# A change to a kernel

A Trainium2 kernel in raw Bass. Each change is traced through the code before it is run; then its result is given, and at the end why.

## The inputs

From the reference program:

~~~python
D_MODEL = 2048
BATCH = 1
SEQ = 256
DEPTH = 1
GRID_W = 64
CTX_LEN = 256
EPS = 1e-6
RWKV_HEADS = 16
RWKV_HEAD = 64
RWKV_DIM = RWKV_HEADS * RWKV_HEAD
DECAY_LORA = 96
AAA_LORA = 96
GATE_LORA = 256
N_DIR = 2
DECAY_SCALE = math.exp(-0.5)
LNX_EPS = 64e-5
MLA_HEADS = 16
Q_LORA = 512
KV_LORA = 512
QK_NOPE = 128
QK_ROPE = 64
V_HEAD = 128
ROPE_THETA = 10000.0
ATTN_SCALE = (QK_NOPE + QK_ROPE) ** -0.5
Q_BLOCK = 128
D_FF = 5632
CONV_W = 3
N_BRANCH = 2
RWKV_IN = 3 * RWKV_DIM + N_DIR * DECAY_LORA + N_DIR * AAA_LORA + GATE_LORA
MLA_IN = Q_LORA + KV_LORA + QK_ROPE
GATE_IN = N_BRANCH * D_MODEL
D_IN = RWKV_IN + MLA_IN + GATE_IN
RWKV_SPLITS = [RWKV_DIM, 2 * RWKV_DIM, 3 * RWKV_DIM,
               3 * RWKV_DIM + N_DIR * DECAY_LORA,
               3 * RWKV_DIM + N_DIR * (DECAY_LORA + AAA_LORA)]
DEPTH_2 = 2
D_POOL = D_MODEL // 2
D_ATTN = D_MODEL // 2
D_MIX = D_POOL + D_ATTN
POOL_WINDOWS = (2, 4, 8, 16)
N_POOL_GROUPS = len(POOL_WINDOWS)
O_POOL_V = 0
def setup_inputs(seed=0):
    out = dict(first_inputs(seed))
    for name, value in second_inputs(seed + 1).items():
        if name != "x":
            out[name + "_2"] = value
    return out
def setup_inputs(seed=0):
    import zlib
    import numpy as np
    out = dict(_drawn_inputs(seed))
    spreads = {}
    factors = {'norm_mix_pre': 4.66,
     'norm_mix_post': 8.0,
     'norm_ffn_pre': 6.715,
     'norm_ffn_post': 8.0,
     'rwkv_k_k': 46.211,
     'rwkv_k_a': 6.018,
     'rwkv_lnx_w': 38.494,
     'rwkv_lnx_b': 37.079,
     'mla_q_norm': 8.0,
     'mla_kv_norm': 8.0,
     'gate_b': 8.0,
     'ffn_conv_b': 8.0,
     'norm_w_2': 4.159,
     'pool_scale_2': 6.495,
     'q_norm_w_2': 8.0,
     'k_norm_w_2': 8.0,
     'lambda_q1_2': 3.711,
     'lambda_k1_2': 23.709,
     'lambda_k2_2': 7.969,
     'subln_w_2': 42.324}
    for name, (base, spread) in spreads.items():
        noise = np.random.default_rng([zlib.crc32(name.encode()), seed]).standard_normal(out[name].shape)
        drawn = base * np.exp(spread * noise) if base else spread * noise
        out[name] = __import__('jax').numpy.asarray(drawn.astype(out[name].dtype))
    for name, factor in factors.items():
        out[name] = (out[name] * factor).astype(out[name].dtype)
    return out
~~~

## The kernel

This version passes the check below. Parts that the changes do not touch are left out, as marked.

~~~python
from contextlib import ExitStack
import numpy as np
import concourse.bass as bass
from concourse import mybir
F32 = mybir.dt.float32
F32R = mybir.dt.float32r
ACT = mybir.ActivationFunctionType
ALU = mybir.AluOpType
AX = mybir.AxisListType
P = 128
D = 2048
DC = D // P
TOK = 256
T2 = 2 * TOK
N = 512
EPS = 1e-6
RW = 1024
LORA = 96
# ... lines 19 to 30 left out
LA = 3
ADA_RAW = 3
ADA_HEAD = 8
HALF = D // 2
PHASES = [("ckv", 1, 16, 4, 3), ("kpe", 1, 16, 1, 0), ("cq", 1, 16, 4, 3), ("mla", 8, 8, 7, 7),
          ("kv", 4, 16, 4, 3), ("r", 2, 16, 4, 3), ("lora", 1, 16, 4, 3), ("gl", 1, 16, 2, 1),
# ... lines 37 to 41 left out
def _bases():
    chunk, block, done = {}, {}, {}
    c = b = d = 0
    for name, n, nc_, nb, nd in PHASES:
        chunk[name], block[name], done[name] = c, b, d
        c, b, d = c + n * nc_, b + n * nb, d + n * nd
# ... lines 48 to 58 stand in the diff
       ("subln", 2), ("lambda", 8)]
VOFF, _o = {}, 0
for _n, _w in VEC:
# ... lines 62 to 129 left out
def head_constants():
    c = np.zeros((P, HCOLS), np.float32)
    half, row = np.arange(P) // 64, np.arange(P) % 32
    for i, n in enumerate("qk"):
# ... lines 134 to 138 left out
def at(labels, label, it=0, base=0):
    return base + it * len(labels) + labels.index(label) + 1
class Own:
    def __init__(self, eng, sem):
        self.eng, self.sem, self.n = eng, sem, 0
# ... lines 144 to 147 left out
def build(nc, A, out):
    ctx = ExitStack()
    with ctx:
        def sem(name):
            return ctx.enter_context(nc.semaphore(name))
        SBUF0 = 16512
        def sb(name, shape, kb, dt=F32):
            return nc.alloc_sbuf_tensor_at(name, shape, dt, offset=SBUF0 + int(kb * 1024))
        psum = ctx.enter_context(nc.psum_tensor("psum", [P, 8, 512], F32))
        PS = [psum[:, i, :] for i in range(8)]
        raw = sb("raw", [P, RAW, 2, N], 0)
        whi = sb("whi", [P, HL, N], 16, F32R)
        wlo = sb("wlo", [P, HL, N], 24, F32R)
        ada_raw = [sb(f"ada_raw{i}", [P, 2, N], kb) for i, kb in enumerate((32, 36, 60.5))]
        red_raw = [sb(f"red_raw{i}", [P, HALF], 32 + 4 * i) for i in range(2)]
        ada_head = sb("ada_head", [P, 8, 2, N], 70 + 64)
# ... lines 164 to 176 left out
        D0 = 70
# ... lines 178 to 200 left out
        qraw = sb("qraw", [P, TOK], D0 + 116)
        qpad = [sb("qpad0", [P, 2, TOK], D0 + 117), sb("qpad1", [P, 2, TOK], 62.5)]
        prob = sb("prob", [P, 4, T2], D0 + 119)
# ... lines 204 to 209 stand in the diff
        junk_e = sb("junk_e", [P, 2, HALF], D0 + 125)
        cond_l = sb("cond_l", [P, 2, D], D0 + 121.75)
        junk_l = sb("junk_l", [P, 2, HALF], D0 + 113.75)
        wl = sb("wl", [P, 2, T2], D0 + 64)
        al = sb("al", [P, 2, T2], D0 + 68)
        gl = sb("gl", [P, 2, TOK], D0 + 72)
# ... lines 216 to 293 left out
        v2 = sb("v2", [P, 4, N], D0 + 112)
# ... lines 295 to 308 left out
        def C(name, a=0, b=None):
            w = dict(CONST)[name]
            return con[:, COFF[name] + a:COFF[name] + (w if b is None else b)]
# ... lines 312 to 324 left out
        w_used = sem("w_used")
        blk_done = sem("blk_done")
        blk_free = sem("blk_free")
        ada_in = [sem(f"ada_in{i}") for i in range(ADA_RAW)]
# ... lines 329 to 335 left out
        red_done = sem("red_done")
# ... lines 337 to 357 left out
        MLA_DVE = ["q", "nmx0", "nmx1", "pn0", "pn1", "nmx2", "nmx3", "pn2", "pn3", "o0", "o1"]
        MLA_ACT = ["exp0", "exp1", "exp2", "exp3", "pT0", "pT1", "pT2", "pT3"]
# ... lines 360 to 365 stand in the diff
        v_in = sem("v_in")
        rw_in2 = sem("rw_in2")
# ... lines 368 to 372 left out
        def scan_steps(*more):
            return [f"Z{d}{i}" for i in range(1, 7) for d in range(2)] + list(more)
# ... lines 375 to 426 left out
        def units_at(l, k, step):
            return [u for u, first in enumerate(STARTS[l]) if first + LAG[l][step] == k]
# ... lines 429 to 458 left out
        def like(buf, dst):
            return buf.rearrange("p (s t) -> p s t", t=TOK) if len(dst.shape) == 3 else buf
        rkv = nc.dram_tensor("rkv", (24, P, T2), F32, kind="Internal").ap()
# ... lines 462 to 466 left out
        def _(sp):
            def seg(view, c0, lc0, nch):
                for r in range(nch // 2):
                    lc = lc0 + 2 * r
                    src = view(r)
# ... lines 472 to 475 left out
                    sp.dma_start(raw[:, slot, :, 0:src.shape[2]], src).then_inc(raw_in[slot], 16)
            def cols(w, col, n=N, r0=0):
# ... lines 478 to 481 left out
            def ada_group(g):
                col = (g + 4) % ADA_HEAD * N
                for kh in range(8):
# ... lines 485 to 487 left out
                    sp.dma_start(ada_head[:, kh, :, :], A["w_ada"][256 * kh:256 * kh + 256, col:col + N].rearrange("(a p) n -> p a n", p=P)).then_inc(ada_hin[kh], 16)
            for g in range(4):
                ada_group(g)
            for r0, r1, g in ((0, 2, 4), (2, 4, 5), (4, 6, 6), (6, 8, 7)):
                seg(cols(w_in, MLA0 + 512, N, r0), C0["ckv"], 2 * r0, 2 * (r1 - r0))
# ... lines 493 to 496 left out
            with sp.Fori(0, 8) as it:
                cu, cq_ = sp.snap(it * N), sp.snap(it * 384)
                seg(cols(A["w_ukv"], cu), C0["mla"] + it * 8, 0, 4)
                seg(cols(A["w_uq"], cq_, 384), C0["mla"] + it * 8, 4, 4)
            with sp.Fori(0, 4) as it:
                col = sp.snap(it * N + RW)
                seg(cols(w_in, col), C0["kv"] + it * 16, 0, 16)
            with sp.Fori(0, 2) as it:
                col = sp.snap(it * N)
                seg(cols(w_in, col), C0["r"] + it * 16, 0, 16)
            seg(cols(w_in, 3 * RW), C0["lora"], 0, 16)
            seg(cols(w_in, 3 * RW + 4 * LORA, 256), C0["gl"], 0, 16)
            with sp.Fori(0, 8) as it:
                col = sp.snap(it * N + GATE0)
                seg(cols(w_in, col), C0["gate"] + it * 16, 0, 16)
            for name, w in (("rproj", "w_rwkv_proj"), ("mproj", "w_mla_proj"), ("wout", "w_out")):
                n = 8 if name == "rproj" else 16
                with sp.Fori(0, 4) as it:
                    col = sp.snap(it * N)
                    seg(cols(A[w], col), C0[name] + it * n, 0, n)
            def down(row0, row1, c0, lc0):
                for n in range(4):
                    seg(lambda r: A["w_down"][bass.ds((row0, row1)[r], 256), n * N:n * N + N].rearrange("(a p) n -> p a n", p=P),
# ... lines 520 to 522 left out
            with sp.Fori(0, 10) as it:
                c = C0["ffn"] + it * 48
                col, r0, r1 = sp.snap(it * N + N), sp.snap(it * N), sp.snap(it * N + 256)
# ... lines 526 to 528 left out
            down(10 * N, 10 * N + 256, C0["ffn1"], 0)
            for l in range(2):
                w = A["w_in_2"][l]
                def pairs(name, col0):
                    with sp.Fori(0, 2) as it:
                        col = sp.snap(it * N + col0)
                        seg(cols(w, col), C0[f"{name}{l}"] + it * 16, 0, 16)
                def heads(it):
                    for i, col in enumerate((2048, 3072, 4096)):
                        seg(cols(w, it * N + col), C0[f"qkv{'ab'[it]}{l}"], 16 * i, 16)
# ... lines 539 to 543 left out
                with sp.Fori(0, 4) as it:
                    col = sp.snap(it * N)
# ... lines 546 to 551 left out
        def _(pool):
            for i in range(4):
                pool.dma_start(xT[:, 4 * i:4 * i + 4, :], A["xT"][:, 4 * i:4 * i + 4, :]).then_inc(xT_in[i], 16)
            def reduce_in(n0, n1):
                for m in range(n0 // 2, n1 // 2):
                    if m >= 2:
                        pool.wait_ge(red_done, 2 * m - 2)
                    pool.dma_start(red_raw[m % 2][:, :], A["w_adaT"][m // 2 * P:m // 2 * P + P, m % 2 * HALF:m % 2 * HALF + HALF]).then_inc(red_in[m % 2], 16)
            def ada_half(w, col, it, j, kh):
                c = 8 * j + kh
                if not isinstance(it, int) or it > 0 or c >= ADA_RAW:
                    pool.wait_ge(ada_used, 24 * it + c - ADA_RAW + 1 + 8 * ADA_HEAD)
                if not isinstance(it, int):
                    pool.sem_inc(pool_gate, 1)
                pool.dma_start(ada_raw[c % ADA_RAW][:, :, :], A[w][256 * kh:256 * kh + 256, bass.ds(col, N)].rearrange("(a p) n -> p a n", p=P)).then_inc(ada_in[c % ADA_RAW], 16)
            pool.wait_ge(mla_dve, 8 * len(MLA_DVE))
            pool.dma_start(o_keep, oT[:, :, :]).then_inc(o_saved, 16)
            pool.dma_start(cond_e[:, :, :], A["cond"]).then_inc(cond_in, 16)
            pool.sem_inc(sh_free, 1)
            reduce_in(0, 4)
            n_red = 4
            for it in range(4):
                if it == 1:
                    pool.wait_ge(cond_ready, 2)
                    pool.dma_start(cond_keep, cond_e[:, :, :]).then_inc(cond_st, 16)
                more = (RED_KV0 if it == 0 else RED_KV)
                reduce_in(n_red, n_red + more)
                n_red += more
                for m in range(4):
                    pool.wait_ge(sh_done, it * 4 + m + 2)
                    pool.dma_start(rkv[it * 4 + 8 + m, :, :], sh_out[:, m, :]).then_inc(sh_st[m], 16)
                for m in range(4):
                    pool.wait_ge(sh_st[m], it * 16 + 16)
                pool.sem_inc(sh_free, 1)
            for it in range(2):
                reduce_in(n_red, n_red + RED_R)
                n_red += RED_R
                for m in range(4):
                    pool.wait_ge(sh_done, it * 4 + 16 + m + 2)
                    pool.dma_start(rkv[it * 4 + m, :, TOK:T2], sh_out[:, m, 0:TOK]).then_inc(sh_st[m], 16)
                for m in range(4):
                    pool.wait_ge(sh_st[m], it * 16 + 80)
# ... lines 594 to 604 stand in the diff
            def lora_in(f0):
                pool.dma_start(lw2[0:LORA, 0:2, :], A["w2"][:, :, bass.ds(f0, P)]).then_inc(rw_in, 16)
                pool.dma_start(lw2[0:LORA, 2:4, :], A["a2"][:, :, bass.ds(f0, P)]).then_inc(rw_in, 16)
            def receptance_in(r0):
                pool.dma_start(r_t[:, :], rkv[bass.ds(r0, 1), :, TOK:T2].rearrange("o p t -> p (o t)")).then_inc(rw_in, 16)
            def values_in(v0):
                pool.dma_start(v_t[:, :], rkv[bass.ds(v0, 1), :, :].rearrange("o p t -> p (o t)")).then_inc(v_in, 16)
            keys_in(8, 0)
# ... lines 613 to 618 stand in the diff
                cols_ = [snap(it * 2 * N + ADA_HEAD * N), snap(it * 2 * N + ADA_HEAD * N + N), snap(it * N)]
                next_ = snap(it * 2 * N + ADA_HEAD * N + 2 * N)
                pool.wait_ge(rw_dve, it * len(RW_DVE) + len(FIRST_DVE))
                pool.sem_inc(pool_gate, 1)
                def group(j, *khs):
                    for kh in khs:
                        ada_half(("w_ada", "w_ada", "w_ada_2")[j], cols_[j], it, j, kh)
# ... lines 626 to 637 left out
                pool.sem_inc(pool_gate, 1)
                if not last:
                    values_in(v1)
                group(2, *range(3, 8))
                if not last:
                    for kh in range(ADA_RAW):
                        ada_half("w_ada", next_, it + 1, 0, kh)
# ... lines 645 to 655 left out
            pool.wait_ge(ada_used, 8 * (ADA_HEAD + 24))
            pool.wait_ge(w_used, C0["gate"] + 8)
            reduce_in(RED_EARLY, RED_EARLY + 4 + 2 * RED_GATE)
            pool.wait_ge(cond_in2, 16)
            pool.dma_start(oT[:, :, :], o_keep).then_inc(o_in, 16)
            reduce_in(RED_EARLY + 4 + 2 * RED_GATE, RED_EARLY + 7 * RED_GATE + 4)
# ... lines 662 to 665 left out
            reduce_in(RED_EARLY + 7 * RED_GATE + 4, RED_ALL)
            pool.wait_ge(u_lo, 44)
            pool.wait_ge(red_done, RED_ALL)
# ... lines 669 to 672 left out
            for l in range(2):
# ... lines 674 to 686 left out
                else:
                    for i in range(2):
                        pool.wait_ge(w_used, C0["out1"] + 16 * i)
# ... lines 690 to 692 left out
        def _(pe):
            def ada_mm(kh, src):
                for kk in range(2):
                    for nh in range(2):
                        t = 32 * (2 * kk + nh)
                        mm = pe.matmul(PS[4][t:t + 32, 0:256], sc[:, 2 * kh + kk, :], src[:, kk, nh * 256:nh * 256 + 256],
                                       start=(kh == 0), stop=(kh == 7), tile_position=(0, t))
                mm.then_inc(ada_used, 1)
            def ada_half(it, j, kh):
                c = 8 * j + kh
                pe.wait_ge(ada_in[c % ADA_RAW], it * 128 + (c // ADA_RAW + 1) * 16)
                if kh == 0:
                    pe.wait_ge(mod_ready, it * 3 + ADA_HEAD + j)
                ada_mm(kh, ada_raw[c % ADA_RAW])
            def ada_final(g, cond):
                pe.wait_ge(ada_out, g + 1)
                for m in range(4):
                    mm = pe.matmul(PS[4][:, 256 + 2 * m:258 + 2 * m], ada_sb[:, (m % 2) * P:(m % 2) * P + P],
                                   C("sel", 4 * cond + 2 * (m // 2), 4 * cond + 2 * (m // 2) + 2), start=True, stop=True)
                mm.then_inc(ada_fin, 1)
            def seg(c0, lc0, nch, b0, nblk, product, each=True, ready=None, between=None, parts=None, back=0):
                for k in range(nch):
# ... lines 715 to 720 left out
                    for m in range(nblk):
# ... lines 722 to 725 left out
                        pairs, dst, first = product(m, k, slot)
# ... lines 727 to 731 left out
                    mm.then_inc(w_used, 1)
                    if between:
                        between(k)
            def rows(xhi, xlo, T, bank=0):
                def product(m, k, slot):
                    wh, wl = whi[:, slot, m * P:m * P + P], wlo[:, slot, m * P:m * P + P]
# ... lines 738 to 742 left out
            def total(n, j, of, src, bank=5, squares=None):
# ... lines 744 to 747 left out
                pe.matmul(PS[bank][:, 0:src.shape[-1]], ones, src, start=(j == 0), stop=(j == of - 1)).then_inc(n_mm, 1)
# ... lines 749 to 764 left out
            def shifts(k):
                if k % 4 == 0 and k < 12:
                    head_group(5 + k // 4)
                if k % 4 == 1 and k < 12:
                    head_final(5 + k // 4)
# ... lines 770 to 776 left out
            seg(C0["ckv"], 0, 16, 0, 4, h2, each=False, ready=0, between=shifts)
            pe.wait_ge(mod_ready, ADA_HEAD)
# ... lines 779 to 782 left out
            def ukv(m, k, slot):
                if m < 2:
                    wh, wl = whi[:, slot, m * P:m * P + P], wlo[:, slot, m * P:m * P + P]
                    return [(wh, ckvhi[:, k, :]), (wh, ckvlo[:, k, :]), (wl, ckvhi[:, k, :])], PS[m][:, :], True
                t = m - 2
                wh, wl = whi[:, slot, 256:512], wlo[:, slot, 256:512]
                xh, xl = ckvhi[:, k, t * P:t * P + P], ckvlo[:, k, t * P:t * P + P]
                return [(xh, wh), (xh, wl), (xl, wh)], PS[2 + t // 2][:, (t % 2) * 256:(t % 2) * 256 + 256], t % 2 == 0
# ... lines 791 to 855 left out
            def first_free(m):
                pe.wait_ge(blk_free, B0["kv"] + min(m - 2, 0))
            seg(C0["kv"], 0, 16, B0["kv"], 4, h2, each=first_free, between=lambda k: attention(7, k))
            for it in range(1, 4):
                seg(C0["kv"] + it * 16, 0, 16, B0["kv"] + it * 4, 4, h2)
            for it in range(2):
                seg(C0["r"] + it * 16, 0, 16, B0["r"] + it * 4, 4, h1)
            def lora(m, k, slot):
                wh, wl_ = whi[:, slot, m * LORA:m * LORA + P], wlo[:, slot, m * LORA:m * LORA + P]
                return [(wh, hhi[:, :, k, :]), (wh, hlo[:, :, k, :]), (wl_, hhi[:, :, k, :])], PS[m][:, :], True
# ... lines 866 to 873 stand in the diff
            ch = lambda c: slice(c * CH, c * CH + CH)
            def key_norms(done, ready):
                ready()
# ... lines 877 to 879 left out
            def lora_rows(done, step, ready):
                ready()
                j = ("w0", "w1", "a0", "a1").index(step)
                done(pe.matmul(PS[5 + j % 2][:, :], lw2[0:LORA, j, :], (wl if j < 2 else al)[0:LORA, j % 2, :], start=True, stop=True), step)
# ... lines 884 to 889 left out
            def chunk_pairs(done, d):
# ... lines 891 to 894 left out
                done(mm, f"al{d}")
# ... lines 896 to 909 left out
            for it in range(8):
# ... lines 911 to 917 left out
                def ada(j, *khs):
                    for kh in khs:
                        ada_half(it, j, kh)
                def from_keys(d):
# ... lines 922 to 924 left out
                    for b in range(2):
                        for i, l in enumerate((b_s[d], k_s[d])):
# ... lines 927 to 930 left out
                def turn(src, label):
                    for b in range(4):
                        mm = pe.transpose(PS[7][:, blk(b)], src[:, blk(b)], ident)
# ... lines 934 to 1054 left out
                ada_final(it * 3 + ADA_HEAD, 0)
# ... lines 1056 to 1080 left out
                ada_final(it * 3 + ADA_HEAD + 1, 0)
                act_at("a1")
                done(pe.matmul(PS[6][:, 0:TOK], bones, bonus[:, :], start=True, stop=True), "bon")
                level_xy(1, 5)
# ... lines 1085 to 1090 stand in the diff
                solve(0)
                ada(2, 1)
                solve(1)
# ... lines 1094 to 1106 left out
                for i in range(1, 7):
# ... lines 1108 to 1116 left out
                    if i == 6:
                        ada_final(it * 3 + ADA_HEAD + 2, 1)
# ... lines 1119 to 1160 left out
            def down(c0, lc0, g, gate_b=None):
                pe.wait_ge(u_lo, g * 4 + 4)
                free = [False, gate_b is not None and (lambda m: pe.wait_ge(blk_free, gate_b + m + 1)),
# ... lines 1164 to 1311 left out
        def _(act):
            own = Own(act, act_own)
            def hi(c0, lcs, width=N):
                for lc in lcs:
                    c = c0 + lc
                    if lc % 2 == 0:
                        act.wait_ge(raw_in[(lc // 2) % RAW], 2 * c0 + 16 * (lc // 8 + 1))
                    if not isinstance(c, int) or c >= HL:
                        act.wait_ge(w_used, c - HL + 1)
                    act.activation(whi[:, lc % HL, 0:width], raw[:, (lc // 2) % RAW, lc % 2, 0:width], ACT.Copy).then_inc(w_hi, 1)
            def ada_take(g):
                act.wait_ge(ada_used, g * 8 + 8)
                act.activation(ada_sb[:, :], PS[4][:, 0:256], ACT.Copy).then_inc(ada_out, 1)
            def block_done(c_end, d0, m, nblk):
                if m < nblk - 1:
                    act.wait_ge(blk_done, d0 + m + 1)
                else:
                    act.wait_ge(w_used, c_end)
            na, nf, nt = [0], [0], [0]
            def square(n, j, src, dst):
                if j >= 2:
                    act.wait_ge(n_mm, M0[n] + j - 1)
                act.activation(dst, src, ACT.Square).then_inc(n_sq, 1)
            def root(n, dst, bank, width, steps=None):
                act.wait_ge(n_mm, M0[n + 1] if steps is None else M0[n] + steps)
                act.activation(dst, PS[bank][:, 0:dst.shape[-1]], ACT.Sqrt, bias=C("eps", 0, 1), scale=1.0 / width).then_inc(n_std, 1)
            def split(n, T, buf, dst):
                for k in range(n):
                    act.wait_ge(n_f32, nf[0] + 1)
                    act.activation(dst(k), like(buf[:, 1 + na[0] % 2, 0:T], dst(k)), ACT.Copy).then_inc(n_hi, 1)
                    na[0] += 1
                    nf[0] += 1
            def shifted_split(T, buf, shift, dst, after, width=N, then=None):
                for k in range(DC):
# ... lines 1346 to 1358 left out
                    act.activation(dst(k), like(f, dst(k)), ACT.Copy).then_inc(n_hi, 1)
# ... lines 1360 to 1384 left out
            for m in range(4):
                block_done(c + 16, D1["ckv"], m, 4)
                act.activation(ckv[:, m, :], PS[m][:, :], ACT.Copy).then_inc(blk_free, 1)
# ... lines 1388 to 1390 left out
            act.wait_ge(w_used, c + 16)
            act.activation(kpe[:, :], PS[4][:, :], ACT.Copy).then_inc(blk_free, 1)
# ... lines 1393 to 1402 left out
            for m in range(4):
                block_done(c + 16, D1["cq"], m, 4)
                act.activation(cq[:, m, :], PS[m][:, 0:TOK], ACT.Copy).then_inc(blk_free, 1)
# ... lines 1406 to 1414 left out
            def turned(a, u):
                act.wait_ge(mla_pe, at(MLA_PE, f"T{u}", a))
                act.activation((probT, probT2)[u // 2][:, :, (u % 2) * P:(u % 2) * P + P],
                               PS[6][:, :].rearrange("p (k q) -> p k q", q=P), ACT.Copy).then_inc(mla_act, 1)
            for it in range(8):
                c = C0["mla"] + it * 8
                d0 = D1["mla"] + it * 7
# ... lines 1422 to 1434 left out
                for m, dst in enumerate((k_sb[it % 2][:, 0, :], k_sb[it % 2][:, 1, :], v_sb[it % 2][:, 0:2, :], v_sb[it % 2][:, 2:4, :])):
                    if m == 3:
                        act.wait_ge(w_used, c + 4)
                    else:
                        act.wait_ge(blk_done, d0 + (1, 2, 4)[m])
                    act.activation(dst, PS[m][:, :], ACT.Copy).then_inc(blk_free, 1)
# ... lines 1441 to 1450 left out
                for m, dst in enumerate((qn[it % 2][:, 0, :], qn[it % 2][:, 1, :], qraw[:, :])):
                    if m == 2:
                        act.wait_ge(w_used, c + 8)
                    else:
                        act.wait_ge(blk_done, d0 + 5 + m + 1)
                    act.activation(dst, PS[m][:, 0:TOK], ACT.Copy).then_inc(blk_free, 1)
            def shifted(c, d0, m, nblk, latents=False, end=16, n=None):
                block_done(c + end, d0, m, nblk)
                act.wait_ge(sh_done, n + 1 - (m if nblk == 4 else 2 + m))
                if latents:
                    act.activation(pad[:, m, 1, 1:TOK + 1], PS[m][:, 0:TOK], ACT.Copy).then_inc(blk_free, 1)
                else:
                    act.activation(pad[:, m, :, 1:TOK + 1], PS[m][:, :].rearrange("p (s t) -> p s t", t=TOK), ACT.Copy).then_inc(blk_free, 1)
            for it in range(4):
                c = C0["kv"] + it * 16
# ... lines 1466 to 1477 left out
                elif it == 1:
                    hi(c, range(LA, LA + 3))
                    act.wait_ge(cond_in, 16)
                    for j in range(2):
                        act.activation(cond_e[:, j, :], cond_e[:, j, :], ACT.Silu).then_inc(cond_ready, 1)
# ... lines 1483 to 1486 left out
                for m in range(4):
                    shifted(c, D1["kv"] + it * 3, m, 4, n=it * 4 + m)
            for it in range(2):
                c = C0["r"] + it * 16
                hi(c, range(LA, 16 + LA))
                for m in range(4):
                    shifted(c, D1["r"] + it * 3, m, 4, True, n=it * 4 + 16 + m)
            c = C0["lora"]
            hi(c, range(LA, 16))
            hi(c, range(16, 16 + LA), 256)
# ... lines 1497 to 1511 stand in the diff
            def key_root(done, pe_at):
                pe_at("kn")
                done(act.activation(knrm[:, :], PS[6][:, 0:8], ACT.Sqrt), "kn")
            def key_spread(done, dve_at):
                dve_at("rc")
                done(act.activation(kn_tok[:, :, :].rearrange("p b (h c) -> p (b h) c", c=CH), knrm[:, :].unsqueeze(2).to_broadcast([P, 8, CH]), ACT.Copy), "nx")
            def lora_out(done, step, pe_at):
                j = ("w0", "w1", "a0", "a1").index(step)
                pe_at(step)
                done(act.activation(sig[:, j, :] if j < 2 else icl[j - 2][:, :], PS[5 + j % 2][:, :], ACT.Sigmoid, bias=pv[:, j:j + 1]), step)
# ... lines 1522 to 1535 left out
            fd = lambda n: act.wait_ge(rw_dve, at(FIRST_DVE, n))
            key_squares(first_done, 0)
            key_root(first_done, fp)
# ... lines 1539 to 1544 stand in the diff
            for it in range(8):
                pe_at = lambda n: act.wait_ge(rw_pe, at(RW_PE, n, it, len(FIRST_PE)))
                dve_at = lambda n: act.wait_ge(rw_dve, at(RW_DVE, n, it, len(FIRST_DVE)))
# ... lines 1548 to 1554 left out
                def a_turned(d):
                    pe_at(f"ta{d}")
                    done(act.activation(atok_r[d][:, :, :, 0:64].rearrange("p h b c -> p b h c"), PS[7][:, :].rearrange("p (b h c) -> p b h c", h=2, c=64), ACT.Copy), f"ta{d}")
                def turned(label, dst):
                    pe_at("trv" if label == "v" else label)
                    done(act.activation(dst[:, :, :], b4(7), ACT.Copy), label)
                def x_out(d, l):
                    pe_at(f"X{d}{l}")
                    done(act.activation(xinv[d][:, :, :], g8(2 * d), ACT.Copy), f"X{d}{l}")
                def y_out(d, l):
                    pe_at(f"Y{d}{l}")
                    done(act.activation(yinv[d][:, :, :], g8(2 * d + 1), ACT.Copy), f"Y{d}{l}")
                def values_out(d):
                    pe_at(f"P1{d}")
                    done(act.activation(atok_r[d][:, :, :, 64:P], PS[7][:, :].rearrange("p (h b c) -> p h b c", h=2, c=64), ACT.Copy), f"P1{d}")
                def solved(d):
                    pe_at(f"WU{d}")
                    done(act.activation(wu[d][:, 0, :, :], b4(2 * d), ACT.Copy), f"WU{d}")
# ... lines 1573 to 1588 left out
                ada_take(it * 3 + ADA_HEAD)
# ... lines 1590 to 1609 left out
                ada_take(it * 3 + ADA_HEAD + 1)
                y_out(1, 5)
                pe_at("g")
                done(act.activation(gsb[:, :], PS[5][:, 0:TOK], ACT.Copy), "gs")
# ... lines 1614 to 1616 left out
                ada_take(it * 3 + ADA_HEAD + 2)
                pe_at("YZ")
                done(act.activation(yacc[:, :].rearrange("p (b e c) -> p b e c", e=2, c=CH), psum[:, 2:4, 0:P].rearrange("p e (b c) -> p b e c", c=CH), ACT.Copy), "yc")
                dve_at("Z16")
                chunk_decays(done)
            def split_hi(src, dst, g, n=4):
                act.activation(dst[:, n * g:n * g + n, :], src[:, n * g:n * g + n, :], ACT.Copy).then_inc(s_hi, 1)
            for half, dst in enumerate((g_rwkv, g_mla)):
                for it in range(4):
                    c, d0 = C0["gate"] + half * 64 + it * 16, D1["gate"] + half * 12 + it * 3
# ... lines 1627 to 1638 left out
                    for m in range(4):
                        block_done(c + 16, d0, m, 4)
                        act.activation(dst[:, bass.ds(it * 4 + m, 1), :], PS[it % 2 * 4 + m][:, 0:TOK].unsqueeze(1), ACT.Sigmoid,
                                       bias=Vd("gate_b", it * 4 + 16 * half + m)).then_inc(blk_free, 1)
            act.wait_ge(w_used, C0["rproj"])
# ... lines 1644 to 1659 left out
            for it in range(4):
# ... lines 1661 to 1671 left out
                for m in range(4):
                    block_done(c + 16, D1["wout"] + it * 3, m, 4)
                    act.activation(wo[:, 4 * it + m, :], PS[m][:, 0:TOK], ACT.Copy).then_inc(blk_free, 1)
# ... lines 1675 to 1682 left out
            def gate_out(c_end, d0):
                for m in range(4):
                    block_done(c_end, d0, m, 4)
                    act.activation(gpad[:, m, 1:TOK + 1], PS[m][:, 0:TOK], ACT.Copy).then_inc(blk_free, 1)
# ... lines 1687 to 1692 left out
            def u_split(b):
                for m in range(4):
                    act.wait_ge(blk_free, b + m + 1)
                    act.activation(uhi[:, m, :], ge[:, m, :], ACT.Copy).then_inc(u_hi, 1)
# ... lines 1697 to 1740 left out
            for l in range(2):
# ... lines 1742 to 1751 left out
                for it in range(2):
                    c = C0[f"poolv{l}"] + it * 16
                    hi(c, range(LA if it else LA + 14, 16 + LA))
                    for m in range(4):
# ... lines 1756 to 1758 left out
                        if l == 0:
                            act.activation(xp[:, m, :, 16:16 + TOK], PS[m][:, :].rearrange("p (s t) -> p s t", t=TOK), ACT.Copy).then_inc(blk_free, 1)
                        else:
                            act.activation(xp[:, m, 1, 16:16 + TOK], PS[m][:, 0:TOK], ACT.Copy).then_inc(blk_free, 1)
                def done(ins):
                    ins.then_inc(at_act[l], 1)
                def heads(it):
# ... lines 1766 to 1773 left out
                    for i in range(3):
# ... lines 1775 to 1790 left out
                        for m in range(4):
                            block_done(c + 16 * i + 16, d0 + 3 * i, m, 4)
                            ts = slice(t0 if i == 0 else 0, T2)
                            dst = qk[:, 4 * i + m, ts] if i < 2 else v2[:, m, :]
                            act.activation(dst, PS[m][:, 0:dst.shape[1]], ACT.Copy).then_inc(blk_free, 1)
# ... lines 1796 to 1823 left out
                def gates(name, it):
                    for k in range(32):
# ... lines 1826 to 1830 left out
                        if it == 1 and k == 31:
                            act.wait_ge(at_dve[l], 2 * len(AT_DVE[l]))
                            act.activation(mixhi0[:, :, t0:T2], mix[:, 0:2, t0:T2], ACT.Copy).then_inc(s_hi, 1)
# ... lines 1834 to 1846 left out
                act.wait_ge(w_used, C0[f"out{l}"])
# ... lines 1848 to 1868 left out
        def _(dve):
            own = Own(dve, dve_own)
            def lo(c0, lcs, width=N):
                for lc in lcs:
                    dve.wait_ge(w_hi, c0 + lc + 1)
                    dve.tensor_tensor(wlo[:, lc % HL, 0:width], raw[:, (lc // 2) % RAW, lc % 2, 0:width],
                                      whi[:, lc % HL, 0:width].bitcast(F32), ALU.subtract).then_inc(w_lo, 1)
            def reduced(n, cond, junk, acc=None):
                m, j = n // 2, n % 2
                dve.wait_ge(red_in[m % 2], 16 * (m // 2) + 16)
                if n >= 2:
                    dve.wait_ge(red_done, n - 1)
                b = m // 2 + 32
                acc = mod2[:, b, j:j + 1] if acc is None else acc[:, j:j + 1]
                dve.tensor_tensor_reduce(junk[:, n % 2, :], red_raw[m % 2][:, :], cond[:, j, m % 2 * HALF:m % 2 * HALF + HALF], 1.0,
                                         acc if m % 2 else V("b_ada_2", b), ALU.mult, ALU.add, acc).then_inc(red_done, 1)
            def ada_bias(g, mod, bias, n):
                dve.wait_ge(ada_fin, g + 1)
                dve.tensor_tensor(mod[:, bass.ds(n, 4), :], PS[4][:, 256:264].rearrange("p (m j) -> p m j", j=2),
                                  Vd(bias, n, 4).unsqueeze(2).to_broadcast([P, 4, 2]), ALU.add).then_inc(mod_ready, 1)
# ... lines 1889 to 1905 left out
            def modulated(T, src, buf, rs, hi_of, lo_of, after, width=N, first=None):
                for k in range(DC):
# ... lines 1908 to 1914 left out
                    dve.tensor_tensor(buf[:, i % 2, 0:T], src(k), rs[:, 0:T], ALU.mult).then_inc(n_tt, 1)
# ... lines 1916 to 1921 left out
            def gained(n, T, src, buf, rs, g, hi_of, lo_of):
                for k in range(n):
# ... lines 1924 to 1928 left out
                    dve.scalar_tensor_tensor(buf[:, 1 + i % 2, 0:T], src(k), g(k), rs[:, 0:T], ALU.mult, ALU.mult).then_inc(n_f32, 1)
                    rest.dst[i] = (lo_of(k), hi_of(k), 1 + i % 2)
# ... lines 1931 to 1934 left out
            dve.tensor_scalar(mu_keep[:, :], V("mu", 0, 30), -1.0, 1.0, ALU.mult, ALU.add)
            dve.tensor_scalar(mu_half[:, :], V("mu", 0, 30), 0.5, None, ALU.mult)
# ... lines 1937 to 1944 left out
            own.then(dve.scalar_tensor_tensor(gain[:, :, :], mod1[:, 16:32, :], 1.0, V("mix_pre", 0, 16).unsqueeze(2).to_broadcast([P, 16, 2]),
# ... lines 1946 to 2002 left out
            for it in range(8):
# ... lines 2004 to 2016 left out
                if it:
                    head(it - 1, 0)
# ... lines 2019 to 2036 stand in the diff
            lo_reduced.n = 0
            for it in range(4):
                c = C0["kv"] + it * 16
                if it == 0:
# ... lines 2041 to 2047 left out
                    lo(c, (9, 10))
                    head(7, 1)
                    own.then(dve.memset(sh_a[:, 0, 0:1], 0.0))
# ... lines 2051 to 2080 stand in the diff
            eye8 = C("eye64").unsqueeze(1).to_broadcast([P, 8, CH])
            TT, TS, STT = dve.tensor_tensor, dve.tensor_scalar, dve.scalar_tensor_tensor
            hb = lambda buf: buf[:, :, :].rearrange("p (h b) c -> p h b c", b=4)
            be = lambda buf: buf[:, :, :].rearrange("p (b e) c -> p b e c", e=2)
            bec = lambda buf: buf[:, :].rearrange("p (b e c) -> p b e c", e=2, c=CH)
            def sums(done, d, act_at):
# ... lines 2087 to 2092 left out
                else:
                    own.then(TT(ex3, tot[d][:, :].unsqueeze(2).to_broadcast([P, 8, CH]), in3, ALU.subtract))
# ... lines 2095 to 2127 left out
            def normed(done, act_at, slot):
# ... lines 2129 to 2133 left out
                done(TT(y_all[:, bass.ds(slot, 1), :], fin[:, 0, :].unsqueeze(1), gsb[:, :].unsqueeze(1), ALU.mult), "out")
# ... lines 2135 to 2152 left out
            fa = lambda n: dve.wait_ge(rw_act, at(FIRST_ACT, n))
            fp = lambda n: dve.wait_ge(rw_pe, at(FIRST_PE, n))
            dve.wait_ge(rw_in, 80)
# ... lines 2156 to 2161 stand in the diff
            key_unit(first_done, fp)
            bonus_keys(first_done)
            for d in range(2):
# ... lines 2165 to 2169 left out
            for it in range(8):
# ... lines 2171 to 2179 left out
                def start_inverse(d):
                    pe_at(f"al{d}")
# ... lines 2182 to 2193 left out
                def chunk_steps(d):
                    pe_at(f"GH{d}")
                    own.then(TT(be(g1t[d]), eb(5, 0), C("eye64").unsqueeze(1).unsqueeze(1).to_broadcast([P, 4, 2, CH]), ALU.add))
                    done(TT(be(hd[d]), eb(5, 256), dec[d][:, :].rearrange("p (b e) -> p b e", e=2).unsqueeze(3).to_broadcast([P, 4, 2, CH]), ALU.mult), f"GH{d}")
# ... lines 2198 to 2208 left out
                def ada(j):
                    if j < 2:
                        ada_bias(it * 3 + ADA_HEAD + j, mod1, "b_ada", it * 8 + 4 * ADA_HEAD + 4 * j)
                    else:
                        ada_bias(it * 3 + ADA_HEAD + j, mod2, "b_ada_2", it * 4)
# ... lines 2214 to 2262 left out
            def split_lo(src, hi_, lo_, g, n=4):
# ... lines 2264 to 2266 left out
                TT(lo_[:, s, :], src[:, s, :], hi_[:, s, :].bitcast(F32), ALU.subtract).then_inc(s_lo, 1)
            def block_done(c_end, d0, m, nblk):
                if m < nblk - 1:
                    dve.wait_ge(blk_done, d0 + m + 1)
                else:
                    dve.wait_ge(w_used, c_end)
# ... lines 2273 to 2283 left out
            for it in range(4):
# ... lines 2285 to 2290 left out
                for m in range(4):
                    block_done(c + 8, D1["rproj"] + it * 3, m, 4)
                    n = bass.ds(it * 4 + m, 1)
                    TT(mrg[:, n, :], PS[it % 2 * 4 + m][:, 0:TOK].unsqueeze(1), g_rwkv[:, n, :], ALU.mult).then_inc(blk_free, 1)
            dve.wait_ge(blk_free, B0["mproj"])
            for it in range(4):
# ... lines 2297 to 2301 left out
                for m in range(4):
                    block_done(c + 16, D1["mproj"] + it * 3, m, 4)
                    n = bass.ds(it * 4 + m, 1)
                    TT(g_mla[:, n, :], PS[it % 2 * 4 + m][:, 0:TOK].unsqueeze(1), g_mla[:, n, :], ALU.mult).then_inc(blk_free, 1)
# ... lines 2306 to 2316 left out
            def residual(n, dst, src, g0, post, ready):
# ... lines 2318 to 2322 left out
                for k in range(DC):
                    if k % 4 == 0:
                        own.then(TT(src[:, k:k + 4, :], src[:, k:k + 4, :], rs[:, 0:TOK].unsqueeze(1).to_broadcast([P, 4, TOK]), ALU.mult))
                    STT(dst(k), src[:, k, :], cf[:, k:k + 1], x1[:, k, :], ALU.mult, ALU.add).then_inc(x1_done, 1)
            def gains(mod, s, g, n=DC):
                own.then(STT(gain[:, :, :], mod[:, s:s + DC, :], 1.0, g.unsqueeze(2).to_broadcast([P, DC, 2]), ALU.add, ALU.mult))
            dve.wait_ge(mod_ready, ADA_HEAD + 24)
# ... lines 2330 to 2385 left out
            dve.wait_ge(red_done, RED_ALL)
            for l in range(2):
# ... lines 2388 to 2538 left out
                def out_add(it, ahead):
# ... lines 2540 to 2550 left out
                    for m in range(4):
# ... lines 2552 to 2556 left out
                        STT(xall[:, n, TOK:T2], PS[m][:, T - TOK:T].unsqueeze(1), gate(0), xall[:, n, TOK:T2], ALU.mult, ALU.add).then_inc(blk_free, 1)
# ... lines 2558 to 2565 left out
def layout(x):
# ... lines 2567 to 2569 left out
    mu = x["rwkv_mu"][0]
# ... lines 2571 to 2591 left out
    cond = np.tile(np.stack([x["c_2"].reshape(D), x["c_ctx_2"].reshape(D)])[None], (P, 1, 1))
# ... lines 2593 to 2598 left out
    lora = lambda w: np.concatenate([w[0].transpose(1, 0, 2), np.zeros((LORA, 2, P), np.float32)], 2)
# ... lines 2600 to 2615 left out
~~~

## The check

Each version is built for the chip and then run in the instruction-level simulator with its race detector on. The run must end, and the outputs must be finite and agree with the reference within bounds. A version can fail by a data race, a semaphore race, a deadlock, NaN or inf, wrong values, a read of memory that it has not written, or a refusal by the build. The simulator fills memory that was never written with NaN and refuses most reads of bytes that still belong to an earlier tile.

## Change 1, to the kernel above

~~~diff
--- before.py
+++ after.py
@@ -48,11 +48,11 @@
     return chunk, block, done
 C0, B0, D1 = _bases()
 RED_FIRST = 8
-RED_KV0, RED_KV, RED_R, RED_GL, RED_GATE, RED_WOUT = 0, 16, 6, 8, 6, 8
+RED_KV0, RED_KV, RED_R, RED_GL, RED_GATE, RED_WOUT = 0, 16, 3, 0, 7, 8
 RED_EARLY = RED_KV0 + 3 * RED_KV + 2 * RED_R + RED_KV + RED_GL
 RED_MID = RED_EARLY + 7 * RED_GATE + 4 * RED_WOUT
 RED_ALL = 256
-RED_FFN = [10 if i < RED_ALL - RED_MID - 90 else 9 for i in range(10)]
+RED_FFN = [11 if i < RED_ALL - RED_MID - 100 else 10 for i in range(10)]
 VEC = [("b_ada", 96), ("mix_pre", 16), ("mix_post", 16), ("ffn_pre", 16), ("ffn_post", 16), ("gate_b", 32),
        ("conv_w0", 44), ("conv_w1", 44), ("conv_w2", 44), ("conv_b", 44), ("q_norm", 4), ("kv_norm", 4),
        ("mu", 30), ("b_ada_2", 96), ("norm_2", 32), ("pool_scale", 16), ("qn_2", 2), ("kn_2", 2),
@@ -204,6 +204,7 @@
         probT = sb("probT", [P, 4, TOK], D0 + 127)
         probT2 = sb("probT2", [P, 4, TOK], D0 + 131)
         pad = sb("pad", [P, 4, 2, TOK + 2], D0 + 106)
+        pad_g = sb("pad_g", [P, 2, TOK + 2], D0 + 0)
         sh_a = sb("sh_a", [P, 2, TOK], D0 + 115)
         sh_out = sb("sh_out", [P, 4, T2], D0 + 117)
         cond_e = sb("cond_e", [P, 2, D], D0 + 74)
@@ -360,6 +361,7 @@
         sh_done = sem("sh_done")
         sh_st = [sem(f"sh_st{i}") for i in range(4)]
         sh_free = sem("sh_free")
+        pad_g_ok = sem("pad_g_ok")
         lora_act = sem("lora_act")
         pool_gate = sem("pool_gate")
         rw_in = sem("rw_in")
@@ -594,11 +596,8 @@
                 pool.sem_inc(sh_free, 1)
             reduce_in(n_red, RED_EARLY)
             pool.wait_ge(cond_st, 16)
-            pool.wait_ge(red_done, RED_EARLY)
-            for c in range(ADA_RAW):
-                ada_half("w_ada", ADA_HEAD * N, 0, 0, c)
             pool.wait_ge(o_saved, 16)
-            pool.wait_ge(sh_done, 31)
+            pool.wait_ge(sh_done, 29)
             def keys_in(k0, r0):
                 pool.dma_start(k_t[:, :], rkv[bass.ds(k0, 1), :, :].rearrange("o p t -> p (o t)")).then_inc(rw_in, 16)
                 pool.dma_start(pv[:, 0:7], A["pvec"][bass.ds(r0, 1), :, :].rearrange("o p t -> p (o t)")).then_inc(rw_in, 16)
@@ -613,6 +612,9 @@
             lora_in(0)
             receptance_in(0)
             values_in(16)
+            pool.wait_ge(red_done, RED_EARLY)
+            for c in range(ADA_RAW):
+                ada_half("w_ada", ADA_HEAD * N, 0, 0, c)
             def pair(it, snap, last):
                 f0, r0, v1 = snap(it * P), snap(it), snap(it + 17)
                 f1, r1, k1 = snap(it * P + P), snap(it + 1), snap(it + 9)
@@ -866,8 +868,8 @@
             seg(C0["lora"], 0, 16, B0["lora"], 4, lora)
             seg(C0["gl"], 0, 16, B0["gl"], 2, h1)
             pe.wait_ge(blk_free, B0["gate"])
-            pe.wait_ge(lora_act, 4)
-            pe.wait_ge(sh_done, 31)
+            pe.wait_ge(lora_act, 2)
+            pe.wait_ge(sh_done, 29)
             HS = [slice(0, 64), slice(64, P)]
             TILES4 = [(h, e) for h in range(2) for e in range(2)]
             blk = lambda b: slice(b * P, b * P + P)
@@ -1085,6 +1087,8 @@
                 ada(2, 0)
                 dve_at("kk")
                 pe.wait_ge(rw_in2, it * 32 + 32)
+                if it == 0:
+                    pe.wait_ge(lora_act, 4)
                 for k in range(2):
                     mm = pe.matmul(PS[5][:, 0:TOK], g2s[:, k, :], gl[:, k, :], start=(k == 0), stop=(k == 1))
                 done(mm, "g")
@@ -1497,15 +1501,16 @@
             for m in range(4):
                 shifted(c, D1["lora"], m, 4, n=24 + m)
             c = C0["gl"]
-            hi(c, range(LA, 16), 256)
-            hi(c, range(16, 16 + LA))
-            for m in range(2):
-                shifted(c, D1["gl"], m, 2, True, n=28 + m)
-            act.wait_ge(sh_done, 31)
+            hi(c, range(LA, 13), 256)
+            act.wait_ge(sh_done, 27)
             for d in range(2):
                 act.activation(wl[0:LORA, d, :], wl[0:LORA, d, :], ACT.Tanh).then_inc(lora_act, 1)
+            hi(c, range(13, 16), 256)
+            hi(c, range(16, 16 + LA))
+            act.wait_ge(pad_g_ok, 1)
             for m in range(2):
-                act.activation(gl[:, m, :], gl[:, m, :], ACT.Sigmoid).then_inc(lora_act, 1)
+                block_done(c + 16, D1["gl"], m, 2)
+                act.activation(pad_g[:, m, 1:TOK + 1], PS[m][:, 0:TOK], ACT.Copy).then_inc(blk_free, 1)
             def key_squares(done, p):
                 act.wait_ge(rw_in, p * 80 + 80)
                 done(act.activation(kk[:, :], k_t[:, :], ACT.Square, scale=pv[:, 4:5]), "sq")
@@ -1539,6 +1544,9 @@
             key_spread(first_done, fd)
             for s in ("w0", "w1", "a0", "a1"):
                 lora_out(first_done, s, fp)
+            act.wait_ge(sh_done, 31)
+            for m in range(2):
+                act.activation(gl[:, m, :], gl[:, m, :], ACT.Sigmoid).then_inc(lora_act, 1)
             for d in range(2):
                 decays(first_done, d, fd)
             chunk_decays(first_done)
@@ -2019,18 +2027,30 @@
                 lo(c, (9, 10))
                 if it:
                     head(it - 1, 1)
-            def shift(m, mu, n, dst, latents=False):
+            def shift(m, mu, n, dst, latents=False, src=None):
                 s = slice(1, 2) if latents else slice(0, 2)
                 dve.wait_ge(blk_free, n[0])
-                src = pad[:, m, s, :]
+                src = pad[:, m, s, :] if src is None else src
                 own.then(dve.tensor_tensor(sh_a[:, s, :], src[:, :, 0:TOK], src[:, :, 2:TOK + 2], ALU.add))
                 own.then(dve.tensor_scalar(sh_a[:, s, :], sh_a[:, s, :], mu_half[:, bass.ds(mu, 1)], None, ALU.mult))
                 dve.scalar_tensor_tensor(dst, src[:, :, 1:TOK + 1], mu_keep[:, bass.ds(mu, 1)], sh_a[:, s, :], ALU.mult, ALU.add).then_inc(sh_done, 1)
                 dve.wait_ge(sh_done, n[1] + 1)
             both = lambda b: b.rearrange("p (s t) -> p s t", t=TOK)
-            def lo_reduced(c, cond, junk, n, skip=0, width=N, after=N):
+            def kv_shift(it, m):
+                if m == 0:
+                    dve.wait_ge(sh_free, it + 1)
+                shift(m, it * 4 + 8 + m, (B0["kv"] + it * 4 + m + 1, it * 4 + m + 1), both(sh_out[:, m, :]))
+            def r_shift(it, m):
+                if m == 0:
+                    dve.wait_ge(sh_free, it + 5)
+                shift(m, it * 4 + m, (B0["r"] + it * 4 + m + 1, it * 4 + 16 + m + 1), sh_out[:, m, 0:TOK].unsqueeze(1), True)
+            def lora_shift(m):
+                shift(m, 24 + m, (B0["lora"] + m + 1, 24 + m + 1), both((wl if m < 2 else al)[:, m % 2, :]))
+            def lo_reduced(c, cond, junk, n, skip=0, width=N, after=N, shifts=None):
                 for i in range(skip, 16):
                     lo(c, (LA + i,), after if LA + i >= 16 else width)
+                    if shifts and i % 2 == 1 and i < 8:
+                        shifts(i // 2)
                     for _ in range((i - skip + 1) * n // (16 - skip) - (i - skip) * n // (16 - skip)):
                         reduced(lo_reduced.n, cond, junk)
                         lo_reduced.n += 1
@@ -2051,30 +2071,26 @@
                     dve.memset(pad[:, :, :, :], 0.0).then_inc(sh_done, 1)
                     lo(c, range(11, 16 + LA))
                 if it == 1:
-                    lo(c, range(LA, LA + 4))
+                    for i in range(4):
+                        lo(c, (LA + i,))
+                        kv_shift(0, i)
                     dve.wait_ge(cond_ready, 2)
                 if it:
-                    lo_reduced(c, cond_e, junk_e, RED_KV, 4 if it == 1 else 0)
-                for m in range(4):
-                    if m == 0:
-                        dve.wait_ge(sh_free, it + 1)
-                    shift(m, it * 4 + 8 + m, (B0["kv"] + it * 4 + m + 1, it * 4 + m + 1), both(sh_out[:, m, :]))
+                    lo_reduced(c, cond_e, junk_e, RED_KV, 4 if it == 1 else 0, shifts=(lambda m: kv_shift(it - 1, m)) if it > 1 else None)
             for it in range(2):
-                c = C0["r"] + it * 16
-                lo_reduced(c, cond_e, junk_e, RED_R)
-                for m in range(4):
-                    if m == 0:
-                        dve.wait_ge(sh_free, it + 5)
-                    shift(m, it * 4 + m, (B0["r"] + it * 4 + m + 1, it * 4 + 16 + m + 1), sh_out[:, m, 0:TOK].unsqueeze(1), True)
-            c = C0["lora"]
-            lo_reduced(c, cond_e, junk_e, RED_KV, after=256)
-            for m in range(4):
-                shift(m, 24 + m, (B0["lora"] + m + 1, 24 + m + 1), both((wl if m < 2 else al)[:, m % 2, :]))
+                lo_reduced(C0["r"] + it * 16, cond_e, junk_e, RED_R, shifts=lambda m: r_shift(0, m) if it else kv_shift(3, m))
+            lo_reduced(C0["lora"], cond_e, junk_e, RED_KV, after=256, shifts=lambda m: r_shift(1, m))
             c = C0["gl"]
-            lo_reduced(c, cond_e, junk_e, RED_GL, width=256)
+            for i in range(16):
+                lo(c, (LA + i,), N if LA + i >= 16 else 256)
+                if i % 2 == 0 and i < 8:
+                    lora_shift(i // 2)
+                if i == 8:
+                    dve.wait_ge(w_used, C0["gl"])
+                    dve.memset(pad_g[:, :, :], 0.0).then_inc(pad_g_ok, 1)
             assert lo_reduced.n == RED_EARLY
-            for m in range(2):
-                shift(m, 28 + m, (B0["gl"] + m + 1, 28 + m + 1), gl[:, m, :].unsqueeze(1), True)
+            def gl_shift(m):
+                shift(m, 28 + m, (B0["gl"] + m + 1, 28 + m + 1), gl[:, m, :].unsqueeze(1), True, pad_g[:, m:m + 1, :])
             m64 = lambda i: C("masks", i * CH, i * CH + CH)
             mask8 = lambda i: m64(i).unsqueeze(1).to_broadcast([P, 8, CH])
             mask4 = lambda i: m64(i).unsqueeze(1).unsqueeze(1).to_broadcast([P, 2, 4, CH])
@@ -2156,6 +2172,8 @@
             for buf in (yacc, bv, gsb):
                 own.then(dve.memset(buf[:, :], 0.0))
             key_inverse(first_done, fa)
+            for m in range(2):
+                gl_shift(m)
             for d in range(2):
                 sums(first_done, d, fa)
             key_directions(first_done, fa)
~~~

### Trace

1. The hunks in order.
   - Constants: RED_R 6→3, RED_GL 8→0, RED_GATE 6→7, and RED_FFN.
   - New SBUF buffer `pad_g` at D0+0, [128,2,258] fp32. New semaphore `pad_g_ok`.
   - Pool queue: the first three `ada_half` loads and the `red_done` wait move behind `values_in(16)`, and the `sh_done` wait drops from 31 to 29.
   - PE: `lora_act` 4→2 and `sh_done` 31→29, with a `lora_act` 4 wait added before the g2s matmul on PS[5].
   - ACT, gl pass: Tanh moves into the middle of the weight splits, and the PSUM copies go to `pad_g`. The Sigmoid on `gl` moves after `lora_out`.
   - DVE: `shift` takes `src`. The shifts of each pass (`kv_shift`, `r_shift`, `lora_shift`) run inside the next pass's `lo_reduced`, and `gl_shift` runs after `key_inverse`. Among the semaphores touched: `sh_done`, `sh_free`, `red_in`, `red_done`, `blk_free`.

2. Constants. RED_EARLY = 0+48+6+16+0 = 70. RED_MID = 70+49+32 = 151. 256−151 = 105, and RED_FFN gives 11 for i<5 and 10 otherwise, so 55+50 = 105. On DVE, `lo_reduced.n` runs 16, 32, 48 after kv 1..3, then 51 and 54 after the two r passes, then 70 after lora. The assert holds, and since only printed calls contribute to it, no left-out call moves this counter before it.

3. Odd counts. The Pool side uses `range(n0 // 2, n1 // 2)`. From n_red 52 to 55 it loads m=26, from 55 to 58 it loads m=27 and 28, and from 58 to 70 it loads m=29..34. No m is skipped or repeated.

4. Shift numbering. The pad memset gives `sh_done` 1. `kv_shift(it, m)` raises it to it*4+m+2, and the Pool store waits `sh_done >= it * 4 + m + 2`. The values match, so only placement needs tracing. ACT refills `pad` in `shifted` after `sh_done >= n + 1 - m`, which is 5 for it=1. That is every shift of pass 0, so the delayed reads of `pad` are covered.

5. Does the delayed shift still let Pool keep DVE fed with `red_raw`? Pool side first:
   - `reduce_in(0, 4)` loads m=0,1, which serve n=0..3.
   - Pool it=0 has more=0, then stores `kv_shift(0, ·)` after `sh_done` 2..5, then increments `sh_free` to 2.
   - Pool it=1 runs `reduce_in(4, 20)`, loading m=2..9 for n up to 19. The last load waits `red_done >= 16`. It then waits `sh_done` 6, 7, 8, 9 for the four stores of `kv_shift(1, ·)`.
   - Pool it=2 runs `reduce_in(20, 36)`, and its first load is m=10.

6. DVE it=1. Four `lo` calls alternate with `kv_shift(0, 0..3)`, where m=0 needs `sh_free` 1, already given. `sh_done` reaches 5. The `cond_ready` wait follows, then `lo_reduced(c, cond_e, junk_e, 16, 4, shifts=None)` does n=0..15. Pool passed `sh_done` 5 before its `reduce_in(4, 20)`, so these loads arrive. `red_done` reaches 16 and this pass completes.

7. DVE it=2, with `shifts` = `kv_shift(1, m)`, skip 0 and n=16, so one `reduced` per i. Shifts fall at i=1,3,5,7, each before that i's reduction:
   - i=0: n=16 (m=8).
   - i=1: `kv_shift(1,0)`, waiting `sh_free >= 2`, met; `sh_done` 6; n=17.
   - i=2: n=18 (m=9).
   - i=3: `kv_shift(1,1)`; `sh_done` 7; n=19.
   - i=4: `lo` of one chunk, then n=20. `m, j = 10, 0`, and `dve.wait_ge(red_in[m % 2], 16 * (m // 2) + 16)` asks `red_in[0] >= 96`.
   
   Loads so far into slot 0 are m=0,2,4,6,8, so `red_in[0]` stands at 80.

8. Can m=10 arrive? It is issued only by Pool it=2. Pool is in it=1 at `pool.wait_ge(sh_done, it * 4 + m + 2)` with m=2, needing 8. `sh_done` is 7. Its next increment is `kv_shift(1,2)`, which DVE issues at i=5, behind the blocked n=20 at i=4. DVE waits for Pool's load, and Pool waits for DVE's shift. Each queue executes its waits in program order, and no other printed line increments `red_in` or could supply the load: the Pool code from its `xT` loads through these loops is printed in full. The cycle does not depend on timing.

9. Why did the old order not close this cycle? There the four shifts of pass 1 followed n=0..15 and preceded n=16. Pool could therefore pass `sh_done` 9 and load m=10 while DVE used the four-item lead, n=16..19. The lead is four reductions, whereas the new placement puts seven (n=16..22) ahead of the fourth shift. `kv_shift(0)` escapes because it comes before any reduction.

10. Later passes.
    - kv it=3 repeats the problem: n=36 is wanted at i=4, while Pool it=2 has loaded only to n=35 and waits for shifts 2 and 3.
    - r it=0 uses n=48..50 and r it=1 uses n=51..53, both within the loaded range.
    - The lora pass wants n=58 at i=4 with n≤57 loaded, which is the same cycle again.

11. The gl pass. HL is 4 (8 KiB / 2 KiB). ACT's `hi` up to lc 12 needs `w_used` c+9, so DVE's `lo` of lc 8, at i=5. `lora_shift(1)`, which gives `sh_done` 27, is at i=2, so the Tanh wait is satisfiable. The `pad_g` memset waits `w_used` C0["gl"], and ACT waits `pad_g_ok`. The padding columns 0 and 257 come from that memset. What occupies D0+0 is in left-out lines, so that overlay stays undecided.

12. The gate reads. The g2s matmul reads `gl` and waits `lora_act` 4, given by the Sigmoids after `sh_done` 31. `gl_shift` sits before `sums` on DVE, and ACT's decays come after the Sigmoids, so no cycle shows there. `lora_rows` reads `wl` and `al` behind `lora_act` 2 and `sh_done` 29, which cover Tanh on `wl` and the last lora shift.

13. Weighing. The certain fault is the wait cycle between Pool and DVE in the third kv pass, at n=20. It is met long before the gl and `pad_g` changes execute. The overlay of `pad_g` is unproved and comes later. No operand or shape refusal appears in the new lines. The forecast is a hang with `red_in[0]` at 80 and `sh_done` at 7.

Verdict before the run: it deadlocks (chance of passing: 3 in 100).

### Result

The version deadlocked.

~~~text
DeadlockException: Deadlock detected!
simulate(): machine quiescent with 42 timeline(s) still parked — deadlock:
  core 0 I-1957: parked on SemWait { wait: SyncWait { sync_type: semaphore, id: 152, ant_name: Some("sh_done"), wait_mode: sem_ge_imm, wait_value: Some(8), wait_reg: None }, receive_overhead_ns: 8 }
  core 0 I-34954: parked on SemWait { wait: SyncWait { sync_type: semaphore, id: 111, ant_name: Some("w_used"), wait_mode: sem_ge_imm, wait_value: Some(153), wait_reg: None }, receive_overhead_ns: 8 }
  core 0 I-41805: parked on SemWait { wait: SyncWait { sync_type: semaphore, id: 130, ant_name: Some("red_in0"), wait_mode: sem_ge_imm, wait_value: Some(96), wait_reg: None }, receive_overhead_ns: 11 }
  core 0 I-50152: parked on SemWait { wait: SyncWait { sync_type: semaphore, id: 110, ant_name: Some("w_lo"), wait_mode: sem_ge_reg, wait_value: None, wait_reg: Some("SP_tmp_450") }, receive_overhead_ns: 0 }
  core 0 I-5435: parked on SemWait { wait: SyncWait { sync_type: semaphore, id: 110, ant_name: Some("w_lo"), wait_mode: sem_ge_imm, wait_value: Some(153), wait_reg: None }, receive_overhead_ns: 29 }
[cut]
~~~

## Trying a fix

Steps 7 and 8 hold: I-1957 is Pool's wait for `sh_done` 8, I-41805 DVE's for `red_in0` 96, tile m=10. Step 10 repeats it twice. Pool must load through n=22, 38 and 60 before those stores; moving its loads keeps the interleaved shifts.

~~~diff
--- before.py
+++ after.py
@@ -577,5 +577,5 @@
                     pool.wait_ge(cond_ready, 2)
                     pool.dma_start(cond_keep, cond_e[:, :, :]).then_inc(cond_st, 16)
-                more = (RED_KV0 if it == 0 else RED_KV)
+                more = (RED_KV0, RED_KV + 4, RED_KV, RED_KV - 4)[it]
                 reduce_in(n_red, n_red + more)
                 n_red += more
@@ -587,6 +587,6 @@
                 pool.sem_inc(sh_free, 1)
             for it in range(2):
-                reduce_in(n_red, n_red + RED_R)
-                n_red += RED_R
+                reduce_in(n_red, n_red + RED_R + 4 * it)
+                n_red += RED_R + 4 * it
                 for m in range(4):
                     pool.wait_ge(sh_done, it * 4 + 16 + m + 2)
~~~

Pool's totals become 24, 40, 52, 55 and 62, then 70. The early last loads m=11, 19 and 30 wait for `red_done` 20, 36 and 58, all reached at i=3, before the fourth shift and behind an `sh_free` already given. The kv total returns to 52, since m=27 would need `red_done` 52 behind `sh_free` 5. The counts close; the hidden risks are the overlays of `pad_g`, the 29 thresholds and the odd gate counts. Chance of passing: 72 in 100.

The patched version passed the check.

The run confirms that the regrouped loads break all three cycles; the patched version was not run on a chip. It cures the fault and keeps the interleaved shifts. The try's "must load through n=22, 38 and 60 before those stores" is too strong: only the fourth store's wait needs that much. Even the first `rkv` store of such a pass now queues behind loads that wait for later reductions.

## Why change 1 failed

The deciding rule comes from the code: each queue meets its waits in program order, so a load placed after a store's wait cannot serve a reduction placed before the shift that ends that wait. Before the change the four shifts of a pass stood ahead of the next pass's reductions. The Trainium skill's "Debugging Trainium Hangs" names an unsatisfiable set of semaphore waits as a hang cause, so a chip would hang as well (not run).

The trace in hindsight. Steps 5, 7 and 8 decided it, and the run parked on exactly their two waits. The parked `w_lo` wait of 153 also fits: kv pass 2 starts at chunk 144, and i=4 finishes lc 7, count 152.

Step 1 is too broad in placing the shifts of each pass inside the next pass's `lo_reduced`: `kv_shift(0, i)` and `lora_shift` stand in plain `lo` loops, as steps 6 and 11 place them. Step 10's repeats recount correctly, but the failing run never reached them; the patched version's load counts cover both. Step 11 rested on left-out lines for what lies at D0+0. The patched version keeps `pad_g` there, so the overlay drew no simulator objection; the chip is not run. Step 12's gate ordering also stands in the patched version.

To carry over. When consumer work is interleaved with steps that a producer queue waits for, count how many items the producer has issued before each wait against how many the consumer needs before the matching increment. Here a lead of four reductions (two loads, m=8 and 9) met five reductions ahead of the third shift and seven ahead of the fourth.
